# A change to a kernel

A Trainium2 kernel in raw Bass. Each change is traced through the code before it is run; then its result is given, and at the end why.

## The inputs

From the reference program:

~~~python
D_MODEL = 1024
BATCH = 1
SEQ = 1024
DEPTH = 1
DEC_BATCH = 8
DEC_SEQ = 1
PAST_LEN = 2048
PAGE_SIZE = 128
HEAD_DIM = 64
MIX_WIDTH = D_MODEL
N_HEADS_A = MIX_WIDTH // 2 // HEAD_DIM
N_HEADS_B = MIX_WIDTH // 2 // HEAD_DIM
N_KV_B = N_HEADS_B // 4
GQA_GROUP = N_HEADS_B // N_KV_B
A_PATTERNS = ((128, 1), (512, 4), (2048, 16))
A_WINDOW_MAX = 2048
B_WINDOW = 128
BLK = 128
D_FF = 2816
NUM_BUCKETS = 32
MAX_DISTANCE = 2048
N_HEADS_TOTAL = N_HEADS_A + N_HEADS_B
ALPHA = (2 * DEPTH) ** 0.25
BETA = (8 * DEPTH) ** -0.25
LN_EPS = 1e-5
NEG = -1e30
SCALE = HEAD_DIM ** -0.5
PROJ_COLS = 3 * N_HEADS_A * HEAD_DIM + N_HEADS_B * HEAD_DIM + 2 * N_KV_B * HEAD_DIM
kernel_name = "hymba_dilated_swa_sink_macaron_deepnorm_step"
~~~

The reference program's inputs, by name, type and shape:

~~~text
x_prompt: float32 [1, 1024, 1024]
x_sample: float32 [8, 1, 1024]
cache_a_k: float32 [1, 8, 2048, 8, 64]
cache_a_v: float32 [1, 8, 2048, 8, 64]
cache_b_k: float32 [1, 8, 128, 2, 64]
cache_b_v: float32 [1, 8, 128, 2, 64]
c_prompt: float32 [1, 1024]
c_sample: float32 [8, 1024]
rel_bias: float32 [32, 16]
w_ada: float32 [1, 1024, 9216]
b_ada: float32 [1, 9216]
ffn1_wg: float32 [1, 1024, 2816]
ffn1_wu: float32 [1, 1024, 2816]
ffn1_wd: float32 [1, 2816, 1024]
w_in: float32 [1, 1024, 2304]
w_out: float32 [1, 1024, 1024]
sinks: float32 [1, 8]
ffn2_wg: float32 [1, 1024, 2816]
ffn2_wu: float32 [1, 1024, 2816]
ffn2_wd: float32 [1, 2816, 1024]
ln_g: float32 [1, 3, 1024]
ln_b: float32 [1, 3, 1024]
~~~

## The kernel

This version passes the check below. Parts that the changes do not touch are left out, as marked.

~~~python
import math
from contextlib import ExitStack
import numpy as np
import concourse.bass as bass
from concourse import mybir
P = 128
D = 1024
KT = D // P
TP = 1024
NS = 8
T = TP + NS
TB = TP // P
NG = 3
TG = T // NG
# ... lines 15 to 17 left out
CH = FT // 2
# ... lines 19 to 25 stand in the diff
ALPHA = 2.0 ** 0.25
# ... lines 27 to 37 left out
    def at(self, name, shape, dtype, offset):
        size = 4 * int(np.prod(shape[1:]))
        assert offset % 32 == 0 and self.base + offset + size <= self.nc.sbuf_usable_end, (name, offset, size)
        return self.nc.alloc_sbuf_tensor_at(name, shape, dtype, offset=self.base + offset)
def up32(n):
    return (n + 31) // 32 * 32
class Numbers:
    def __init__(self, steps):
        self.of = {s: n + 1 for n, s in enumerate(steps)}
        self.total = len(self.of)
    def __getitem__(self, step):
        return self.of[step]
# ... lines 50 to 63 left out
def constants():
    hot = np.zeros((33, 4, EXT), np.float32)
    for kind, step in enumerate(STEPS_OF):
# ... lines 67 to 73 left out
    for j in range(EXTA):
        dist = TP - 1 - j
        times = sum(0 <= dist <= P * step and dist % step == 0 for step in STEPS_OF[:3])
        if times:
            joint[t5_bucket(np.array(dist)), j] = 8.0
            joint[32, j] = 8.0 * math.log(times)
# ... lines 80 to 87 stand in the diff
    with ctx:
        arena = Arena(nc)
        def sem(name):
            return ctx.enter_context(nc.semaphore(name))
        def dram(name, shape):
            return nc.dram_tensor(name, shape, F32, kind="Internal").ap()
        off = 0
        Y = arena.at("Y", [P, KT, T], F32, off); off += 4 * KT * T
        HOFF = off
        Hhi = arena.at("Hhi", [P, KT, T], F32R, off); off += 4 * KT * T
        Hlo = arena.at("Hlo", [P, KT, T], F32R, off); off += 4 * KT * T
        WOFF = off
        Whi, Wlo = [], []
        wbytes = 4 * KT * P
# ... lines 102 to 107 left out
        RAW = []
        for i in range(3):
            RAW.append(arena.at(f"RAW{i}", [P, KT, P], F32, off)); off += wbytes
        ident = arena.at("ident", [P, P], F32, off); off += 4 * P
# ... lines 112 to 124 left out
        BIG = off
        projT = arena.at("projT", [P, PT, T], F32, BIG)
        PROJ_END = BIG + up32(4 * PT * T)
# ... lines 128 to 140 left out
        ADA = []
# ... lines 142 to 163 left out
        psum = ctx.enter_context(nc.psum_tensor("psum", [P, 8, 512], F32))
        bank = [psum[:, i, :] for i in range(8)]
        MISC = 7
        def group(g):
            return slice(g * TG, (g + 1) * TG)
        def mm3(pe, out, whi, wlo, xhi, xlo, first, last):
            pe.matmul(out, whi, xhi, start=first, stop=False)
            pe.matmul(out, whi, xlo, start=False, stop=False)
            return pe.matmul(out, wlo, xhi, start=False, stop=last)
# ... lines 173 to 180 left out
        raw_in = [sem(f"raw_in{i}") for i in range(3)]
        out_stored = sem("out_stored")
# ... lines 183 to 203 left out
        W = {"ffn1": ffn[1].w, "proj": Stream("proj"), "wout": Stream("wout"), "ffn2": ffn[2].w}
# ... lines 205 to 213 left out
        proj_done, proj_evac = sem("proj_done"), sem("proj_evac")
# ... lines 215 to 217 left out
        ln_lo, ln_y, ln_small = (sem(x) for x in ("ln_lo", "ln_y", "ln_small"))
# ... lines 219 to 222 left out
            def at(self, g):
                return NG * self.i + g + 1
# ... lines 225 to 229 left out
        ln = {i: Norm(i) for i in (1, 2, 3)}
        MEAN_BANK, VAR_BANK = (0, 1, 2), (7, 6, 5)
        INPUT = {"ffn1": init, "proj": ln[1], "ffn2": ln[2]}
        block = ctx.enter_context(nc.Block())
# ... lines 234 to 239 left out
        def split_lo(pool, phase, slot, raw, q):
            pool.wait_ge(W[phase].hi, q + 1)
            pool.tensor_tensor(Wlo[slot][:, :, :], RAW[raw][:, :, :], Whi[slot][:, :, :].bitcast(F32),
                               ALU.subtract).then_inc(W[phase].ready, 1)
# ... lines 244 to 249 left out
        def ffn_fetch_chunk(sp, x, c, slots=range(6)):
# ... lines 251 to 423 left out
            def step(ins):
                prep_steps[0] += 1
                ins.then_inc(mod_prep, 1)
                dve.wait_ge(mod_prep, prep_steps[0])
# ... lines 428 to 477 left out
            def step(ins):
                small_steps[0] += 1
                ins.then_inc(ln_small, 1)
                dve.wait_ge(ln_small, small_steps[0])
# ... lines 482 to 585 left out
        def norm_pool(pool, n, split_after=None):
            for g in range(NG):
                for half in range(2):
                    ks = slice(4 * half, 4 * half + 4)
                    pool.wait_ge(ln_hi, n.half_at(g, half))
                    pool.tensor_tensor(Hlo[:, ks, group(g)], NT[g % 2][:, ks, :], Hhi[:, ks, group(g)].bitcast(F32),
                                       ALU.subtract).then_inc(ln_lo, 1)
                if split_after and g in split_after:
                    ffn_split_lo(pool, ffn[1], 0, split_after[g])
        win = io["w_in"][0].rearrange("(k p) n -> p k n", p=P)
        def pair_split_hi(act, phase, done, i, j):
# ... lines 597 to 632 stand in the diff
                sp.wait_ge(W["wout"].ready, 2 * i + j + 1)
                cols = bass.ds((2 * i + j) * P, P)
                sp.dma_start(RAW[j][:, 0:4, :], wout[0:4 * P, cols].rearrange("(k p) n -> p k n", p=P)).then_inc(raw_in[j], 16)
                for s in range(2):
                    rows = wout[(4 + 2 * s) * P:(6 + 2 * s) * P, cols].rearrange("(t p) n -> p t n", p=HD)
                    sp.dma_start(RAW[j][HD * s:HD * s + HD, 4:8, :], rows).then_inc(raw_in[j], 16)
        out_ready, out_pe, out_act = sem("out_ready"), sem("out_pe"), sem("out_act")
        out_slot = [sem(f"out_slot{i}") for i in range(4)]
        OUT_BANKS = ((3, 4), (0, 1))
# ... lines 642 to 666 left out
        VT = arena.at("VT", [P, TB, 10, HD], F32, o); o += 4 * TB * 10 * HD
        BIASA = arena.at("BIASA", [P, NH, TP], F32, o); o += 4 * NH * TP
        tail = o
# ... lines 670 to 674 left out
        U_NEG = arena.at("U_NEG", [P, 3, NH], F32, o); o += 96
# ... lines 676 to 681 left out
        PTB = [arena.at(f"PTB{i}", [P, 2, 2, 4, P], F32, WOFF + 8192 * i) for i in range(2)]
        PTA0 = arena.at("PTA0", [P, 2, 4, 512], F32, BIG + 4 * T * TVA)
# ... lines 684 to 694 stand in the diff
        s_done, s_read, exp_done = sem("s_done"), sem("s_read"), sem("exp_done")
        sink_sum, sink_exp, den_sum, rden_done, normed = (sem(x) for x in (
            "sink_sum", "sink_exp", "den_sum", "rden_done", "normed"))
        t_done, pv_done, o_evac_b, o_evac_a = sem("t_done"), sem("pv_done"), sem("o_evac_b"), sem("o_evac_a")
# ... lines 699 to 710 left out
            return [(e, list(range(4 * c, min(4 * c + 4, i + 1)))) for e in range(2) for c in range(steps(u))]
# ... lines 712 to 717 stand in the diff
            if u >= UNITS or st >= steps(u):
# ... lines 719 to 832 left out
        def turn_evac(eng, u, half):
            i = u % TB
            for n, (e, kbs) in enumerate(pieces(u)):
# ... lines 836 to 838 left out
                eng.wait_ge(t_done, p + 1)
                if is_b(u):
                    if u >= 2:
                        eng.wait_ge(pv_done, u - 1)
# ... lines 843 to 848 stand in the diff
                        eng.wait_ge(pv_done, TB)
                    if s and t == 0 and kbs[0] >= 4:
                        eng.wait_ge(s_read, 2 * STEP_AT[TB])
                    table = PTA0 if s == 0 else PTA1 if kbs[0] < 4 else PTA2
                    dst = table[:, e, 0:len(kbs), (i % 4) * P:(i % 4 + 1) * P]
                    src = bank[4 + p % 2][:, 0:len(kbs) * P].rearrange("p (k q) -> p k q", q=P)
                if p % 2:
                    eng.tensor_copy(dst, src).then_inc(t_evac[1], 1)
                else:
                    eng.activation(dst, src, ACT.Copy).then_inc(t_evac[0], 1)
        def values_pe(pe, u):
# ... lines 860 to 862 left out
            pe.wait_ge(t_evac[0], (PIECE_AT[u + 1] + 1) // 2)
# ... lines 864 to 872 stand in the diff
                    for e in range(2):
                        last = pe.matmul(out[HD * e:HD * e + HD, :], VT[:, i + 1 - nb + kb, NH + e, :],
                                         PTB[u % 2][:, kb, e, :, :].rearrange("p t q -> p (t q)"),
                                         start=(kb == 0), stop=(kb == nb - 1))
            else:
                t, s = u // TB - 1, i // 4
                for kb in range(4 * s + 4):
                    lo = max(0, kb - 4 * s) * P
# ... lines 881 to 885 left out
        def outs_act(act, u):
# ... lines 887 to 899 stand in the diff
                                      ACT.Copy)
            last.then_inc(mix_split_hi, 1)
        def attention_pe(pe):
            for u in range(2):
# ... lines 904 to 913 stand in the diff
                for st in range(2):
                    scores_dve(dve, u, st)
            recip_dve(dve, 0)
            for u in range(UNITS):
                scores_dve(dve, u + 2, 0)
                turn_evac(dve, u, 0)
                scores_dve(dve, u + 2, 1)
# ... lines 921 to 926 stand in the diff
                for e in range(2):
                    exp_act(act, u, e)
            for u in range(UNITS):
                for half in range(2):
                    turn_evac(act, u, half)
# ... lines 932 to 960 stand in the diff
                sp.dma_start(io["bk_prompt"][0, 0].rearrange("t h d -> t (h d)"), KST[3][:, 512:640]).then_inc(out_stored, 16)
# ... lines 962 to 980 stand in the diff
        SR = arena.at("SR", [ROWS, 4, P + 1], F32, o); o += up32(16 * (P + 1))
        SBIAS = arena.at("SBIAS", [ROWS, 4, P + 1], F32, o); o += up32(16 * (P + 1))
# ... lines 983 to 1000 stand in the diff
        samp_done, new_out, new_in = (sem(x) for x in ("samp_done", "new_out", "new_in"))
        q_spread, q_copied, prd_own = sem("q_spread"), sem("q_copied"), sem("prd_own")
        samp_in = [sem(f"samp_in{i}") for i in range(3)]
        sampv_in = [sem(f"sampv_in{i}") for i in range(3)]
        BY_DVE = (2, 5)
        samp_tables = sem("samp_tables")
        prd_done, red_done, sampv_done = sem("prd_done"), sem("red_done"), sem("sampv_done")
        def cache_rows(name, n, step):
            rows = io[name][0, n].rearrange("(p s) h d -> p s (h d)", s=step)
# ... lines 1010 to 1014 left out
        def keys_sp(sp, n):
            if n >= 3:
                sp.wait_ge(red_done, n - 2)
            samp_load(sp, "k", n, n % 3, samp_in[n % 3])
        def samp_values_sp(sp, n):
            if n < 3:
                sp.wait_ge(red_done, max(m for m in range(NS) if m % 3 == n) + 1)
            else:
# ... lines 1023 to 1029 stand in the diff
            sp.wait_ge(kv_turned, TB)
            sp.wait_ge(bias_out, 80)
            sp.dma_start(who[:, :], io["const_who"]).then_inc(samp_tables, 16)
            sp.dma_start(SV1[:, SINK], bass.AP(io["sinks"].tensor, 0, [[0, NS], [1, NH], [1, 1]])).then_inc(samp_tables, 16)
            for k in range(4):
                sp.dma_start(SBIAS[:, k, :], bass.AP(bias_heads.tensor, k * NH * EXT + P - 1,
                                                     [[0, NS], [EXT, NH], [1, P + 1]])).then_inc(samp_tables, 16)
        def samp_new_sp(sp):
            sp.wait_ge(samp_dve, samp_at["new"])
            sp.dma_start(new_rows.rearrange("a (n h) -> n a h", h=NH), SNEWT[:, :, :]).then_inc(new_out, 16)
            sp.wait_ge(new_out, 16)
            for a in range(2):
                sp.dma_start(SV1[:, 14 + a:15 + a], bass.AP(new_rows.tensor, a * ROWS, [[1, ROWS], [1, 1]])).then_inc(new_in, 16)
        def samp_products(eng, n):
# ... lines 1044 to 1046 left out
            if n >= 2:
                eng.wait_ge(red_done, n - 1)
# ... lines 1049 to 1051 left out
            for g in range(2):
                last = eng.tensor_tensor(PRDB[n % 2][:, 4 * g:4 * g + 4, :],
                                         QB[n % 2][:, :].rearrange("p (t s d) -> p s t d", s=2, d=HD)[:, g],
# ... lines 1055 to 1062 stand in the diff
                samp_products(dve, n)
                dve.wait_ge(prd_own, BY_DVE.index(n) + 1)
            else:
                dve.wait_ge(prd_done, n + 1 - sum(m < n for m in BY_DVE))
            dve.tensor_reduce(sT[:, 0:3, n, :], SK[n % 3][:, 0:1536].rearrange("p (s h d) -> p s h d", s=3, h=NH),
# ... lines 1068 to 1145 stand in the diff
            step("newc", dve.tensor_tensor(SR[:, 3, P:], SBIAS[:, 3, P:], SV1[:, 15:16], ALU.add))
            step("max_a", dve.tensor_reduce(SV1[:, 0:1], SR[:, 0:3, :].rearrange("p s k -> p (s k)"), AXX, ALU.max))
            step("max_b", dve.tensor_reduce(SV1[:, 1:2], SR[:, 3, :], AXX, ALU.max))
# ... lines 1149 to 1154 stand in the diff
            step("p_a", dve.tensor_scalar(SR[:, 0:3, :], SR[:, 0:3, :], SV1[:, 6:7], None, ALU.mult))
# ... lines 1156 to 1185 stand in the diff
            act.activation(flat, flat, ACT.Exp, bias=SV1[:, 2:3], scale=SCALE, accum_out=SV1[:, 4:5])
            act.activation(SR[:, 3, :], SR[:, 3, :], ACT.Exp, bias=SV1[:, 3:4], scale=SCALE, accum_out=SV1[:, 5:6])
            act.activation(SV1[:, EXPSINK], SV1[:, SINK], ACT.Exp, bias=SV1[:, 3:4]).then_inc(samp_act, 1)
        def out_half(eng, b, half):
            rows = P if b < TB else NS
            dst = OUTT[b % 4] if b < TB else OUTS
            eng.wait_ge(out_pe, b + 1)
            if 4 <= b < TB:
                eng.wait_ge(out_slot[b % 4], 16 * (b // 4))
            src = bank[OUT_BANKS[b % 2][half]][0:rows, :]
# ... lines 1196 to 1202 left out
        def _(sp):
# ... lines 1204 to 1245 left out
                ada_fetch(sp, 15, 8 + half, half)
# ... lines 1247 to 1276 stand in the diff
                wout_fetch(sp, i)
# ... lines 1278 to 1280 left out
            for b in range(TB):
                sp.wait_ge(out_ready, b + 1)
                sp.dma_start(io["y_prompt"][0, b * P:(b + 1) * P, :], OUTT[b % 4][:, :]).then_inc(out_slot[b % 4], 16)
# ... lines 1284 to 1289 left out
        def _(pool):
# ... lines 1291 to 1308 left out
            ffn_pool(pool, ffn[1], CH - 1, False)
# ... lines 1310 to 1319 stand in the diff
            for g in range(NG):
# ... lines 1321 to 1338 left out
        def _(act):
# ... lines 1340 to 1348 left out
            act.activation(Y[:, :, TP:], bank[6][:, 0:KT * NS].rearrange("p (k n) -> p k n", n=NS),
                           ACT.Copy).then_inc(setup_act, 1)
# ... lines 1351 to 1356 left out
            act.wait_ge(ffn[1].up_done, 6 * CH + 6)
# ... lines 1358 to 1374 stand in the diff
            mix_hi(act, 0)
# ... lines 1376 to 1393 left out
        def _(dve):
# ... lines 1395 to 1431 left out
            norm_dve(dve, ln[1])
# ... lines 1433 to 1440 stand in the diff
            samples_in(dve)
# ... lines 1442 to 1458 left out
        def _(pe):
# ... lines 1460 to 1502 left out
            ffn_pe(pe, ffn[1], 9)
# ... lines 1504 to 1524 stand in the diff
            norm_pe(pe, ln[2])
# ... lines 1526 to 1529 left out
            for b in range(TB + 1):
                cols = slice(b * P, (b + 1) * P) if b < TB else slice(TP, T)
                rows = P if b < TB else NS
# ... lines 1533 to 1539 left out
def kernel(**inputs):
# ... lines 1541 to 1545 left out
    arrays, io = {}, {}
# ... lines 1547 to 1549 left out
        io[name] = nc.dram_tensor(f"in_{name}", a.shape, _mybir.dt.from_np(a.dtype), kind="ExternalInput").ap()
    for name, shape in OUTPUTS:
        io[name] = nc.dram_tensor(f"out_{name}", shape, _mybir.dt.float32, kind="ExternalOutput").ap()
# ... lines 1553 to 1555 left out
~~~

## The check

Each version is built for the chip and then run in the instruction-level simulator with its race detector on. The run must end, and the outputs must be finite and agree with the reference within bounds. A version can fail by a data race, a semaphore race, a deadlock, NaN or inf, wrong values, a read of memory that it has not written, or a refusal by the build. The simulator fills memory that was never written with NaN and refuses most reads of bytes that still belong to an earlier tile.

## Change 1, to the kernel above

~~~diff
--- before.py
+++ after.py
@@ -19,7 +19,7 @@
 HD = 64
 NH = 8
 PT = 18
-TQA, TKA, TVA, TQB, TKB, TVB = 0, 4, 8, 12, 16, 17
+TQA, TQB, TKA, TKB, TVA, TVB = 0, 4, 8, 12, 13, 17
 MODS = 9
 MT = MODS * KT
 NC1 = 1 + NS
@@ -80,8 +80,9 @@
         else:
             joint[32, j] = 8.0 * NEG
     rows = np.arange(NS * NH)
-    who = np.concatenate([rows[:, None] // NH == np.arange(NS), rows[:, None] % NH == np.arange(NH),
-                          rows[:, None] % NH // 4 == np.arange(2)], 1).astype(np.float32)
+    own, none = rows[:, None] // NH == np.arange(NS), np.zeros((NS * NH, NS))
+    head = np.concatenate([rows[:, None] % NH == np.arange(NH), rows[:, None] % NH // 4 == np.arange(2)], 1)
+    who = np.block([[own, none, head], [none, own, head]]).astype(np.float32)
     return {"const_hot": hot, "const_joint": joint, "const_who": who}
 def build(nc, io):
     ctx = ExitStack()
@@ -597,36 +598,44 @@
             if done is not None:
                 act.wait_ge(done, NG * (2 * i + j) - NG)
             split_hi(act, phase, j, j, i)
+        def tile_pe(pe, phase, done, evac, i, j, h_numbers, h_sem):
+            pe.wait_ge(W[phase].ready, 2 * i + j + 3)
+            for g in range(NG):
+                pe.wait_ge(h_sem, h_numbers[g])
+                u = NG * j + g
+                pe.wait_ge(evac, 6 * i + u + 1)
+                for k in range(KT):
+                    last = mm3(pe, bank[u][:, 0:TG], Whi[j][:, k, :], Wlo[j][:, k, :],
+                               Hhi[:, k, group(g)], Hlo[:, k, group(g)], k == 0, k == KT - 1)
+                last.then_inc(done, 1)
         def pair_pe(pe, phase, done, evac, i, h_numbers, h_sem):
             for j in range(2):
-                pe.wait_ge(W[phase].ready, 2 * i + j + 3)
-                for g in range(NG):
-                    pe.wait_ge(h_sem, h_numbers[g])
-                    u = NG * j + g
-                    pe.wait_ge(evac, 6 * i + u + 1)
-                    for k in range(KT):
-                        last = mm3(pe, bank[u][:, 0:TG], Whi[j][:, k, :], Wlo[j][:, k, :],
-                                   Hhi[:, k, group(g)], Hlo[:, k, group(g)], k == 0, k == KT - 1)
-                    last.then_inc(done, 1)
-        def proj_fetch(sp, i):
-            for j in range(2):
-                sp.wait_ge(W["proj"].ready, 2 * i + j + 1)
-                for k in (0, 4):
-                    sp.dma_start(RAW[j][:, k:k + 4, :], win[:, k:k + 4, bass.ds((2 * i + j) * P, P)]).then_inc(raw_in[j], 16)
-        def query_b_fetch(sp, t):
-            q, raw = TQB + t, t % 2
+                tile_pe(pe, phase, done, evac, i, j, h_numbers, h_sem)
+        SOURCE = {TKB: 16, TVB: 17}
+        SOURCE.update({TQA + t: t for t in range(4)})
+        SOURCE.update({TKA + t: 4 + t for t in range(4)})
+        SOURCE.update({TVA + t: 8 + t for t in range(4)})
+        def tile_fetch(sp, q):
+            raw = q % 2
             sp.wait_ge(W["proj"].ready, q + 1)
-            for s in range(2):
-                col = TQB * P + (4 * s + t) * HD
-                sp.dma_start(RAW[raw][:, :, HD * s:HD * s + HD], win[:, :, col:col + HD]).then_inc(raw_in[raw], 16)
+            if TQB <= q < TQB + 4:
+                for s in range(2):
+                    col = 12 * P + (4 * s + q - TQB) * HD
+                    sp.dma_start(RAW[raw][:, :, HD * s:HD * s + HD], win[:, :, col:col + HD]).then_inc(raw_in[raw], 16)
+                return
+            for k in (0, 4):
+                sp.dma_start(RAW[raw][:, k:k + 4, :], win[:, k:k + 4, SOURCE[q] * P:SOURCE[q] * P + P]
+                             ).then_inc(raw_in[raw], 16)
+        def tile_act(act, i, j, more):
+            for g in range(NG):
+                act.wait_ge(proj_done, 6 * i + NG * j + g + 1)
+                act.activation(projT[:, bass.ds(2 * i + j, 1), group(g)], bank[NG * j + g][:, 0:TG],
+                               ACT.Copy).then_inc(proj_evac, 1)
+            if more:
+                pair_split_hi(act, "proj", proj_done, i + 1, j)
         def proj_act(act, i, more):
             for j in range(2):
-                for g in range(NG):
-                    act.wait_ge(proj_done, 6 * i + NG * j + g + 1)
-                    act.activation(projT[:, bass.ds(2 * i + j, 1), group(g)], bank[NG * j + g][:, 0:TG],
-                                   ACT.Copy).then_inc(proj_evac, 1)
-                if more:
-                    pair_split_hi(act, "proj", proj_done, i + 1, j)
+                tile_act(act, i, j, more)
         wout = io["w_out"][0]
         def wout_fetch(sp, i):
             for j in range(2):
@@ -684,11 +693,12 @@
         PTA1 = arena.at("PTA1", [P, 2, 4, 512], F32, WOFF)
         PTA2 = arena.at("PTA2", [P, 2, 4, 512], F32, BIG + 4 * T * TVB)
         KST = [arena.at(f"KST{i}", [P, 10 * HD], F32, PROJ_END + 2560 * i) for i in range(4)]
-        RS = arena.at("RS", [NS, PT * P], F32, WOFF)
         new_rows = dram("new_rows", (2, NS * NH))
+        y_rows = dram("y_rows", (P, KT * T))
+        y_saved, y_back = sem("y_saved"), sem("y_back")
         akp = io["ak_prompt"][0, 0].rearrange("t h d -> t (h d)")
         av_heads = io["av_prompt"][0, 0]
-        kv_turned, kv_evac = sem("kv_turned"), sem("kv_evac")
+        kv_turned, k_evac, v_evac = sem("kv_turned"), sem("k_evac"), sem("v_evac")
         k_stored = [sem(f"k_stored{i}") for i in range(4)]
         v_stored = sem("v_stored")
         bb_in, ba_in, nsink_set = sem("bb_in"), sem("ba_in"), sem("nsink_set")
@@ -712,6 +722,8 @@
         STEP_AT = [sum(steps(v) for v in range(u)) for u in range(UNITS + 1)]
         PIECE_AT = [sum(len(pieces(v)) for v in range(u)) for u in range(UNITS + 1)]
         GROUP_END = list(range(TB)) + [TB + TB * t + 4 * s + 3 for t in range(4) for s in range(2)]
+        def out_bank(w):
+            return 6 if w < TB else 6 + w % 2
         def slot(u, e):
             return SLOT[(2 * u + e) % 6]
         def scores_pe(pe, u, st):
@@ -843,6 +855,8 @@
                     dst, src = PTB[u % 2][:, kbs[0], e, :, :].rearrange("p t q -> p (t q)"), bank[4 + p % 2]
                 else:
                     t, s = u // TB - 1, i // 4
+                    if u == TB:
+                        eng.wait_ge(samp_done, 1)
                     if t:
                         eng.wait_ge(pv_done, TB + 2 * (t - 1) + s + 1)
                     elif s:
@@ -864,9 +878,11 @@
             pe.wait_ge(t_evac[1], PIECE_AT[u + 1] // 2)
             if w >= TB + 2:
                 pe.wait_ge(o_evac_a, w - TB - 1)
-            elif w >= 2:
-                pe.wait_ge(o_evac_b, w - 1)
-            out = bank[6 + w % 2]
+            elif w == TB + 1:
+                pe.wait_ge(samp_done, 1)
+            elif w:
+                pe.wait_ge(o_evac_b, w)
+            out = bank[out_bank(w)]
             if is_b(u):
                 nb = min(i, 1) + 1
                 for kb in range(nb):
@@ -887,13 +903,13 @@
             if u >= 0 and is_b(u):
                 act.wait_ge(pv_done, u + 1)
                 act.activation(projT[:, TQB:TQB + 4, u * P:(u + 1) * P],
-                               bank[6 + u % 2].rearrange("p (t q) -> p t q", q=P), ACT.Copy).then_inc(o_evac_b, 1)
+                               bank[out_bank(u)].rearrange("p (t q) -> p t q", q=P), ACT.Copy).then_inc(o_evac_b, 1)
         def outs_dve(dve, u):
             if u in GROUP_END and not is_b(u):
                 w = GROUP_END.index(u)
                 t, s = u // TB - 1, u % TB // 4
                 dve.wait_ge(pv_done, w + 1)
-                dve.tensor_copy(projT[:, TQA + t, s * 512:(s + 1) * 512], bank[6 + w % 2]).then_inc(o_evac_a, 1)
+                dve.tensor_copy(projT[:, TQA + t, s * 512:(s + 1) * 512], bank[out_bank(w)]).then_inc(o_evac_a, 1)
         def mix_hi(act, g):
             for half, tile in enumerate((TQA, TQB)):
                 last = act.activation(Hhi[:, 4 * half:4 * half + 4, group(g)], projT[:, tile:tile + 4, group(g)],
@@ -904,10 +920,16 @@
                 for st in range(2):
                     scores_pe(pe, u, st)
             for u in range(UNITS):
+                if u == 2:
+                    samp_rows_turn_pe(pe)
                 for half in range(2):
                     scores_pe(pe, u + 2, half)
                     turn_pe(pe, u, half)
+                    if u == 7 and half == 0:
+                        samp_out_pe(pe)
                 values_pe(pe, u - 1)
+                if 3 <= u < 6:
+                    samp_values_pe(pe, range(3 * u - 9, min(3 * u - 6, NS)))
             values_pe(pe, UNITS - 1)
         def attention_dve(dve):
             for u in range(2):
@@ -921,6 +943,8 @@
                 recip_dve(dve, u + 1)
                 turn_evac(dve, u, 1)
                 outs_dve(dve, u - 1)
+                if u in SAMPLE_STEPS:
+                    SAMPLE_STEPS[u](dve)
             outs_dve(dve, UNITS - 1)
         def attention_act(act):
             for u in range(2):
@@ -932,29 +956,36 @@
                 for e in range(2):
                     exp_act(act, u + 2, e)
                 outs_act(act, u - 1)
+                if u == 0:
+                    samp_act_run(act)
         def attention_pool(pool):
             for u in range(UNITS):
                 norm_unit_pool(pool, u)
         def kv_pe(pe, b):
-            if b:
-                pe.wait_ge(kv_evac, 2 * b)
+            if b == 1:
+                pe.wait_ge(samp_dve, samp_at["rows2"])
+            if b >= 2:
+                pe.wait_ge(k_evac, b - 1)
+                pe.wait_ge(v_evac, b - 1)
             for which, tiles in enumerate((list(range(TKA, TKA + 4)) + [TKB], list(range(TVA, TVA + 4)) + [TVB])):
                 for n, t in enumerate(tiles):
-                    last = pe.transpose(bank[2 * which + n // 4][:, (n % 4) * P:(n % 4 + 1) * P],
+                    last = pe.transpose(bank[4 * (b % 2) + 2 * which + n // 4][:, (n % 4) * P:(n % 4 + 1) * P],
                                         projT[:, t, b * P:(b + 1) * P], ident[:, :])
             last.then_inc(kv_turned, 1)
         def kv_act(act, b):
             act.wait_ge(kv_turned, b + 1)
             if b >= 4:
                 act.wait_ge(k_stored[b % 4], 16)
-            act.activation(KST[b % 4][:, 0:512], bank[0], ACT.Copy)
-            act.activation(KST[b % 4][:, 512:640], bank[1][:, 0:P], ACT.Copy).then_inc(kv_evac, 1)
+            act.activation(KST[b % 4][:, 0:512], bank[4 * (b % 2)], ACT.Copy)
+            act.activation(KST[b % 4][:, 512:640], bank[4 * (b % 2) + 1][:, 0:P], ACT.Copy).then_inc(k_evac, 1)
         def kv_dve(dve, b):
-            dve.wait_ge(kv_evac, 2 * b + 1)
-            dve.tensor_copy(VT[:, b, 0:NH, 0:HD], bank[2].rearrange("p (h a) -> p h a", a=HD))
-            dve.tensor_copy(VT[:, b, NH:, 0:HD], bank[3][:, 0:P].rearrange("p (h a) -> p h a", a=HD)).then_inc(kv_evac, 1)
+            dve.wait_ge(kv_turned, b + 1)
+            low, high = bank[4 * (b % 2) + 2], bank[4 * (b % 2) + 3]
+            dve.tensor_copy(VT[:, b, 0:NH, 0:HD], low.rearrange("p (h a) -> p h a", a=HD))
+            dve.tensor_copy(VT[:, b, NH:, 0:HD], high[:, 0:P].rearrange("p (h a) -> p h a", a=HD)).then_inc(v_evac, 1)
         def kv_sp(sp, b):
-            sp.wait_ge(kv_evac, 2 * b + 2)
+            sp.wait_ge(k_evac, b + 1)
+            sp.wait_ge(v_evac, b + 1)
             sp.dma_start(akp[b * P:(b + 1) * P, :], KST[b % 4][:, 0:512]).then_inc(k_stored[b % 4], 16)
             sp.dma_start(av_heads[b * P:(b + 1) * P, :, :], VT[:, b, 0:NH, 0:HD]).then_inc(v_stored, 16)
             if b == TB - 1:
@@ -962,19 +993,19 @@
                 sp.dma_start(io["bv_prompt"][0, 0], VT[:, b, NH:, 0:HD]).then_inc(out_stored, 16)
         def table_b_sp(sp):
             sp.wait_ge(bias_spread, 32)
+            sp.wait_ge(red_done, NS)
             sp.dma_start(BIASB[:, :, :], bass.AP(bias_rows.tensor, P - 1, [[NH * EXT - 1, P], [EXT, NH], [1, 2 * P]])).then_inc(bb_in, 16)
             sp.dma_start(sinkb[:, :], bass.AP(io["sinks"].tensor, 0, [[0, P], [1, NH]])).then_inc(bb_in, 16)
         def table_a_sp(sp):
             sp.dma_start(BIASA[:, :, :], bass.AP(joint_rows.tensor, P - 1, [[NH * EXTA - 1, P], [EXTA, NH], [1, TP]])).then_inc(ba_in, 16)
         KC = 3 * NH * HD + 2 * HD
-        SK = [arena.at("SK0", [P, KC], F32, WOFF + 4 * PT * P), arena.at("SK1", [P, KC], F32, WOFF + 4 * PT * P + 4 * KC),
-              arena.at("SK2", [P, KC], F32, tail)]
-        PRDB = [arena.at(f"PRDB{i}", [P, NH, HD], F32, tail + 4 * KC + 2048 * i) for i in range(2)]
-        assert tail + 4 * KC + 4096 + 2048 <= tail + 12 * TP + 512
-        o = WOFF + 4 * PT * P + 8 * KC
-        QA = [arena.at("QA0", [P, NH * HD], F32, o), arena.at("QA1", [P, NH * HD], F32, o + 4096)]
-        QB = [arena.at("QB0", [P, NH * HD], F32, o + 2048), arena.at("QB1", [P, NH * HD], F32, tail + 4 * KC + 4096)]
-        assert o + 6144 <= WOFF + 7 * wbytes
+        SK = [arena.at(f"SK{i}", [P, KC], F32, 4 * KC * i) for i in range(3)]
+        RS = arena.at("RS", [NS, PT * P], F32, 12 * KC)
+        assert 12 * KC + 4 * PT * P <= 4 * KT * T
+        PRDB = [arena.at(f"PRDB{i}", [P, NH, HD], F32, WOFF + 4 * wbytes + 2 * wbytes + 2048 * i) for i in range(2)]
+        o = PROJ_END + 10240
+        QA = [arena.at(f"QA{i}", [P, NH * HD], F32, o + 4096 * i) for i in range(2)]
+        QB = [arena.at(f"QB{i}", [P, NH * HD], F32, o + 4096 * i + 2048) for i in range(2)]
         ROWS = NS * NH
         sT = arena.at("sT", [P, 4, NS, NH], F32, SILUOFF)
         o = BIG + 4 * T * TVA
@@ -983,18 +1014,17 @@
         SV1 = arena.at("SV1", [ROWS, 64], F32, o); o += 256
         NEW = arena.at("NEW", [NS, 2, NH, HD], F32, o); o += 4 * 2 * NH * HD
         SNEWT = arena.at("SNEWT", [NS, 2, NH], F32, o); o += 4 * 2 * NH
-        MA = arena.at("MA", [ROWS, NH, HD], F32, o); o += 4 * NH * HD
-        MB = arena.at("MB", [ROWS, NH, HD], F32, o); o += 4 * NH * HD
+        MAB = arena.at("MAB", [P, NH, HD], F32, o); o += 4 * NH * HD
         assert o <= BIG + 4 * T * (TVA + 4)
         o = PROJ_END
         PZ = arena.at("PZ", [P, NS, 4, ROWS], F32, o); o += 4 * NS * 4 * ROWS
         PN = arena.at("PN", [NS, 2, ROWS], F32, o); o += 8 * ROWS
         assert o <= PROJ_END + 10592
         o = BIG + 4 * T * TVB
-        OBG = arena.at("OBG", [ROWS, 2, HD], F32, o)
-        OBS = arena.at("OBS", [ROWS, HD], F32, o + 512)
+        OBG = arena.at("OBG", [P, 2, HD], F32, o)
+        OBS = arena.at("OBS", [P, HD], F32, o + 512)
         DN = arena.at("DN", [ROWS, 2, NS], F32, o + 768)
-        who = arena.at("who", [ROWS, NS + NH + 2], F32, o + 832)
+        who = arena.at("who", [P, 2 * NS + NH + 2], F32, o + 832)
         MAX_, NEGM, DEN, RDEN = (slice(2 * i, 2 * i + 2) for i in range(4))
         SINK, SINK8, EXPSINK = (slice(i, i + 1) for i in (11, 12, 13))
         samp_pe, samp_act, samp_dve = sem("samp_pe"), sem("samp_act"), sem("samp_dve")
@@ -1023,7 +1053,7 @@
                 sp.wait_ge(sampv_done, n - 2)
             samp_load(sp, "v", n, n % 3, sampv_in[n % 3])
         def samp_outs_sp(sp):
-            sp.wait_ge(samp_dve, samp_at["rows"])
+            sp.wait_ge(samp_dve, samp_at["rows2"])
             for name, t, w in (("ak_sample", TKA, 4), ("av_sample", TVA, 4), ("bk_sample", TKB, 1), ("bv_sample", TVB, 1)):
                 sp.dma_start(io[name][0].rearrange("n t h d -> (n t) (h d)"), RS[:, t * P:(t + w) * P]).then_inc(out_stored, 16)
         def samp_tables_sp(sp):
@@ -1055,8 +1085,11 @@
                                          k[:, g:g + 1, :].to_broadcast([P, 4, HD]), ALU.mult)
             last.then_inc(prd_own if n in BY_DVE else prd_done, 1)
         def samp_prod_pool(pool):
-            for n in range(NS):
-                if n not in BY_DVE:
+            for q in range(8, PT + 1):
+                if q < PT:
+                    split_lo(pool, "proj", q % 2, q % 2, q)
+                n = q - 11
+                if 0 <= n < NS and n not in BY_DVE:
                     samp_products(pool, n)
         def samp_sum_dve(dve, n):
             if n in BY_DVE:
@@ -1068,78 +1101,98 @@
                               AXX, ALU.add)
             dve.tensor_reduce(sT[:, 3, n, :], PRDB[n % 2][:, :, :], AXX, ALU.add).then_inc(red_done, 1)
         def spread_pe(pe, n):
-            if n >= 2:
-                pe.wait_ge(q_copied, n - 1)
+            if n:
+                pe.wait_ge(q_copied, n)
+            else:
+                pe.wait_ge(samp_dve, samp_at["rows1"])
             one = ident[0:NS, n:n + 1].to_broadcast([NS, P])
-            pe.matmul(bank[4 + 2 * (n % 2)], one, RS[:, TQA * P:(TQA + 4) * P], start=True, stop=True)
-            pe.matmul(bank[5 + 2 * (n % 2)], one, RS[:, TQB * P:(TQB + 4) * P], start=True, stop=True).then_inc(q_spread, 1)
+            pe.matmul(bank[6], one, RS[:, TQA * P:(TQA + 4) * P], start=True, stop=True)
+            pe.matmul(bank[7], one, RS[:, TQB * P:(TQB + 4) * P], start=True, stop=True).then_inc(q_spread, 1)
         def spread_act(act, n):
             act.wait_ge(q_spread, n + 1)
             if n >= 2:
                 act.wait_ge(red_done, n - 1)
-            act.activation(QA[n % 2][:, :], bank[4 + 2 * (n % 2)], ACT.Copy)
-            act.activation(QB[n % 2][:, :], bank[5 + 2 * (n % 2)], ACT.Copy).then_inc(q_copied, 1)
-        def samp_rows_pe(pe):
-            for t in range(PT):
-                last = pe.transpose(bank[t // 4][0:NS, (t % 4) * P:(t % 4 + 1) * P], projT[:, t, TP:], ident[:, :])
+            act.activation(QA[n % 2][:, :], bank[6], ACT.Copy)
+            act.activation(QB[n % 2][:, :], bank[7], ACT.Copy).then_inc(q_copied, 1)
+        ROW_BANKS = {t: (6 + (t % 8) // 4 if t < 16 else 5, t % 4 * P) for t in range(PT)}
+        def samp_rows_pe(pe, tiles):
+            pe.wait_ge(proj_evac, NG * (tiles[-1] + 1) + 6)
+            for t in tiles:
+                at, col = ROW_BANKS[t]
+                last = pe.transpose(bank[at][0:NS, col:col + P], projT[:, t, TP:], ident[:, :])
             last.then_inc(samp_pe, 1)
-        def samp_pe_run(pe):
+        def samp_scores_pe(pe):
             pe.wait_ge(red_done, NS)
             for s in range(4):
-                last = pe.transpose(bank[0][0:ROWS, s * P:(s + 1) * P], sT[:, s, :, :].rearrange("p n h -> p (n h)"), ident[:, :])
+                last = pe.transpose(bank[7][0:ROWS, s * P:(s + 1) * P], sT[:, s, :, :].rearrange("p n h -> p (n h)"), ident[:, :])
             last.then_inc(samp_pe, 1)
+        def samp_rows_turn_pe(pe):
             pe.wait_ge(samp_dve, samp_at["d"])
             for s in range(4):
-                pe.transpose(bank[1][:, s * ROWS:(s + 1) * ROWS], SR[:, s, 0:P], ident[0:ROWS, 0:ROWS])
+                pe.transpose(bank[7][:, s * ROWS:(s + 1) * ROWS], SR[:, s, 0:P], ident[0:ROWS, 0:ROWS])
             for a in range(2):
-                last = pe.transpose(bank[2][0:NS, a * ROWS:(a + 1) * ROWS], DN[:, a, :], ident[0:ROWS, 0:ROWS])
+                last = pe.transpose(bank[7][0:NS, (4 + a) * ROWS:(5 + a) * ROWS], DN[:, a, :], ident[0:ROWS, 0:ROWS])
             last.then_inc(samp_pe, 1)
-            pe.wait_ge(samp_dve, samp_at["pz"])
-            oa, ob = bank[3][0:ROWS, :], bank[4][0:ROWS, 0:2 * HD]
-            for n in range(NS):
+        def samp_values_pe(pe, samples):
+            if samples[0] == 0:
+                pe.wait_ge(samp_dve, samp_at["pz"])
+            oa, ob = bank[7][0:ROWS, :], bank[7][ROWS:, 0:2 * HD]
+            for n in samples:
                 slot = n % 3
                 pe.wait_ge(sampv_in[slot], 64 * (n // 3 + 1))
                 for s in range(3):
                     pe.matmul(oa, PZ[:, n, s, :], SK[slot][:, s * 512:(s + 1) * 512], start=(n == 0 and s == 0), stop=False)
                 pe.matmul(ob, PZ[:, n, 3, :], SK[slot][:, 1536:], start=(n == 0), stop=False).then_inc(sampv_done, 1)
-            pe.matmul(oa, PN[:, 0, :], RS[:, TVA * P:(TVA + 4) * P], start=False, stop=True)
-            pe.matmul(ob, PN[:, 1, :], RS[:, TVB * P:(TVB + 1) * P], start=False, stop=True).then_inc(samp_pe, 1)
+            if samples[-1] == NS - 1:
+                pe.matmul(oa, PN[:, 0, :], RS[:, TVA * P:(TVA + 4) * P], start=False, stop=True)
+                pe.matmul(ob, PN[:, 1, :], RS[:, TVB * P:(TVB + 1) * P], start=False, stop=True).then_inc(samp_pe, 1)
+        def samp_out_pe(pe):
             pe.wait_ge(samp_dve, samp_at["mb"])
-            for t in range(KT):
-                src = (MA if t < 4 else MB)[:, 2 * (t % 4):2 * (t % 4) + 2, :].rearrange("p h d -> p (h d)")
-                last = pe.matmul(bank[5][:, t * NS:(t + 1) * NS], src, who[:, 0:NS], start=True, stop=True)
+            for t in range(4):
+                src = MAB[:, 2 * t:2 * t + 2, :].rearrange("p h d -> p (h d)")
+                last = pe.matmul(bank[7][:, t * 2 * NS:(t + 1) * 2 * NS], src, who[:, 0:2 * NS], start=True, stop=True)
             last.then_inc(samp_pe, 1)
-        samp_at = Numbers(["rows", "new_mul", "new", "pz0", "bias", "newc", "max_a", "max_b", "sink8", "max_bs", "negm",
+        samp_at = Numbers(["rows1", "rows2", "new_mul", "new", "pz0", "bias", "newc", "max_a", "max_b", "sink8", "max_bs", "negm",
                            "den", "rden", "p_a", "p_b", "pnew_a", "pnew_b", "d_a", "d", "pz", "ma", "obg", "obs", "mb",
                            "out"])
-        def samp_dve_run(dve):
+        def samp_step(dve, name, ins):
+            ins.then_inc(samp_dve, 1)
+            dve.wait_ge(samp_dve, samp_at[name])
+        def samp_keys_dve(dve):
+            dve.wait_ge(samp_pe, 1)
+            for k in range(2):
+                last = dve.tensor_copy(RS[:, k * 512:(k + 1) * 512], bank[6 + k][0:NS, :])
+            samp_step(dve, "rows1", last)
+            for n in range(NS):
+                samp_sum_dve(dve, n)
+            dve.wait_ge(samp_pe, 2)
+            for k in range(2):
+                dve.tensor_copy(RS[:, (2 + k) * 512:(3 + k) * 512], bank[6 + k][0:NS, :])
+            samp_step(dve, "rows2", dve.tensor_copy(RS[:, 4 * 512:], bank[5][0:NS, 0:2 * P]))
+            for b in range(TB):
+                kv_dve(dve, b)
+        def samp_new_dve(dve):
             def step(name, ins):
-                ins.then_inc(samp_dve, 1)
-                dve.wait_ge(samp_dve, samp_at[name])
-            dve.wait_ge(samp_pe, 1)
-            for k in range(5):
-                w = 512 if k < 4 else 256
-                last = dve.tensor_copy(RS[:, k * 512:k * 512 + w], bank[k][0:NS, 0:w])
-            step("rows", last)
-            for n in range(NS):
-                kv_dve(dve, n)
-                samp_sum_dve(dve, n)
+                samp_step(dve, name, ins)
             dve.wait_ge(kv_turned, TB)
             heads = RS[:, :].rearrange("p (h d) -> p h d", d=HD)
-            dve.tensor_tensor(NEW[:, 0, :, :], heads[:, 0:8, :], heads[:, 8:16, :], ALU.mult)
+            dve.tensor_tensor(NEW[:, 0, :, :], heads[:, 0:8, :], heads[:, 2 * TKA:2 * TKA + 8, :], ALU.mult)
             for g in range(2):
                 last = dve.tensor_tensor(NEW[:, 1, 4 * g:4 * g + 4, :],
-                                         heads[:, 24:32, :].rearrange("p (t s) d -> p s t d", s=2)[:, g],
-                                         heads[:, 32 + g:33 + g, :].to_broadcast([NS, 4, HD]), ALU.mult)
+                                         heads[:, 2 * TQB:2 * TQB + 8, :].rearrange("p (t s) d -> p s t d", s=2)[:, g],
+                                         heads[:, 2 * TKB + g:2 * TKB + g + 1, :].to_broadcast([NS, 4, HD]), ALU.mult)
             step("new_mul", last)
             step("new", dve.tensor_reduce(SNEWT[:, :, :], NEW[:, :, :, :], AXX, ALU.add))
             for b in range(4):
                 dve.wait_ge(k_stored[b], 32)
             dve.wait_ge(out_stored, 16 * 6)
             step("pz0", dve.memset(PZ[:, :, :, :], 0.0))
-            dve.wait_ge(samp_pe, 2)
+        def samp_max_dve(dve):
+            def step(name, ins):
+                samp_step(dve, name, ins)
+            dve.wait_ge(samp_pe, 3)
             dve.wait_ge(samp_tables, 16 * 6)
-            step("bias", dve.tensor_tensor(SR[:, :, 0:P], bank[0][0:ROWS, :].rearrange("p (s k) -> p s k", s=4),
+            step("bias", dve.tensor_tensor(SR[:, :, 0:P], bank[7][0:ROWS, :].rearrange("p (s k) -> p s k", s=4),
                                            SBIAS[:, :, 0:P], ALU.add))
             dve.wait_ge(new_in, 32)
             dve.tensor_tensor(SR[:, 0:3, P:], SBIAS[:, 0:3, P:], SV1[:, 14:15].unsqueeze(1).to_broadcast([ROWS, 3, 1]), ALU.add)
@@ -1149,6 +1202,9 @@
             step("sink8", dve.tensor_scalar(SV1[:, SINK8], SV1[:, SINK], 1.0 / SCALE, None, ALU.mult))
             step("max_bs", dve.tensor_tensor(SV1[:, 1:2], SV1[:, 1:2], SV1[:, SINK8], ALU.max))
             step("negm", dve.tensor_scalar(SV1[:, NEGM], SV1[:, MAX_], -SCALE, None, ALU.mult))
+        def samp_prob_dve(dve):
+            def step(name, ins):
+                samp_step(dve, name, ins)
             dve.wait_ge(samp_act, 1)
             step("den", dve.tensor_tensor(SV1[:, 5:6], SV1[:, 5:6], SV1[:, EXPSINK], ALU.add))
             step("rden", dve.reciprocal(SV1[:, RDEN], SV1[:, DEN]))
@@ -1156,30 +1212,36 @@
             step("p_b", dve.tensor_scalar(SR[:, 3, :], SR[:, 3, :], SV1[:, 7:8], None, ALU.mult))
             step("pnew_a", dve.tensor_reduce(SV1[:, 8:9], SR[:, 0:3, P], AXX, ALU.add))
             step("pnew_b", dve.tensor_copy(SV1[:, 9:10], SR[:, 3, P:]))
-            step("d_a", dve.tensor_scalar(DN[:, 0, :], who[:, 0:NS], SV1[:, 8:9], None, ALU.mult))
-            step("d", dve.tensor_scalar(DN[:, 1, :], who[:, 0:NS], SV1[:, 9:10], None, ALU.mult))
-            dve.wait_ge(samp_pe, 3)
+            step("d_a", dve.tensor_scalar(DN[:, 0, :], who[0:ROWS, 0:NS], SV1[:, 8:9], None, ALU.mult))
+            step("d", dve.tensor_scalar(DN[:, 1, :], who[0:ROWS, 0:NS], SV1[:, 9:10], None, ALU.mult))
+        def samp_spread_dve(dve):
+            dve.wait_ge(samp_pe, 4)
             pz = PZ[:, :, :, :]
             diag = bass.AP(pz.tensor, pz.offset, [list(pz.ap[0]), [4 * ROWS + NH, NS], [ROWS, 4], [1, NH]])
-            dve.tensor_copy(diag, bank[1][:, 0:4 * ROWS].rearrange("p (s n h) -> p n s h", s=4, h=NH))
-            step("pz", dve.tensor_copy(PN[:, :, :], bank[2][0:NS, 0:2 * ROWS].rearrange("p (a r) -> p a r", a=2)))
-            dve.wait_ge(samp_pe, 4)
-            own = who[:, NS:NS + NH].unsqueeze(2).to_broadcast([ROWS, NH, HD])
-            step("ma", dve.tensor_tensor(MA[:, :, :], bank[3][0:ROWS, :].rearrange("p (h d) -> p h d", d=HD), own, ALU.mult))
-            step("obg", dve.tensor_tensor(OBG[:, :, :], bank[4][0:ROWS, 0:2 * HD].rearrange("p (g d) -> p g d", g=2),
-                                          who[:, NS + NH:].unsqueeze(2).to_broadcast([ROWS, 2, HD]), ALU.mult))
-            step("obs", dve.tensor_tensor(OBS[:, :], OBG[:, 0, :], OBG[:, 1, :], ALU.add))
+            dve.tensor_copy(diag, bank[7][:, 0:4 * ROWS].rearrange("p (s n h) -> p n s h", s=4, h=NH))
+            samp_step(dve, "pz", dve.tensor_copy(PN[:, :, :], bank[7][0:NS, 4 * ROWS:6 * ROWS].rearrange("p (a r) -> p a r", a=2)))
+        def samp_pick_dve(dve):
+            def step(name, ins):
+                samp_step(dve, name, ins)
+            dve.wait_ge(samp_pe, 5)
+            own = who[0:ROWS, 2 * NS:2 * NS + NH].unsqueeze(2).to_broadcast([ROWS, NH, HD])
+            step("ma", dve.tensor_tensor(MAB[0:ROWS, :, :], bank[7][0:ROWS, :].rearrange("p (h d) -> p h d", d=HD), own, ALU.mult))
+            step("obg", dve.tensor_tensor(OBG[ROWS:, :, :], bank[7][ROWS:, 0:2 * HD].rearrange("p (g d) -> p g d", g=2),
+                                          who[ROWS:, 2 * NS + NH:].unsqueeze(2).to_broadcast([ROWS, 2, HD]), ALU.mult))
+            step("obs", dve.tensor_tensor(OBS[ROWS:, :], OBG[ROWS:, 0, :], OBG[ROWS:, 1, :], ALU.add))
             for g in range(2):
-                last = dve.tensor_tensor(MB[:, :, :].rearrange("p (t s) d -> p s t d", s=2)[:, g],
-                                         OBS[:, :].unsqueeze(1).to_broadcast([ROWS, 4, HD]),
-                                         who[:, NS + 4 * g:NS + 4 * g + 4].unsqueeze(2).to_broadcast([ROWS, 4, HD]),
+                last = dve.tensor_tensor(MAB[ROWS:, :, :].rearrange("p (t s) d -> p s t d", s=2)[:, g],
+                                         OBS[ROWS:, :].unsqueeze(1).to_broadcast([ROWS, 4, HD]),
+                                         who[ROWS:, 2 * NS + 4 * g:2 * NS + 4 * g + 4].unsqueeze(2).to_broadcast([ROWS, 4, HD]),
                                          ALU.mult)
             step("mb", last)
-            dve.wait_ge(samp_pe, 5)
-            o5 = bank[5][:, 0:KT * NS].rearrange("p (t n) -> p t n", n=NS)
-            dve.tensor_copy(projT[:, TQA:TQA + 4, TP:], o5[:, 0:4, :])
-            step("out", dve.tensor_copy(projT[:, TQB:TQB + 4, TP:], o5[:, 4:8, :]))
+        def samp_out_dve(dve):
+            dve.wait_ge(samp_pe, 6)
+            o5 = bank[7][:, 0:KT * NS].rearrange("p (t n) -> p t n", n=NS)
+            dve.tensor_copy(projT[:, TQA:TQA + 4, TP:], o5[:, 0:8:2, :])
+            samp_step(dve, "out", dve.tensor_copy(projT[:, TQB:TQB + 4, TP:], o5[:, 1:8:2, :]))
             dve.sem_inc(samp_done, 1)
+        SAMPLE_STEPS = {0: samp_max_dve, 1: samp_prob_dve, 2: samp_spread_dve, 6: samp_pick_dve, 7: samp_out_dve}
         def samp_act_run(act):
             act.wait_ge(samp_dve, samp_at["negm"])
             flat = SR[:, 0:3, :].rearrange("p s k -> p (s k)")
@@ -1247,30 +1309,38 @@
             with sp.Fori(9, CH) as c:
                 ffn_fetch_chunk(sp, ffn[1], c)
             after_phase(sp, "proj")
-            with sp.Fori(0, TQB // 2) as i:
-                proj_fetch(sp, i)
-            for t in range(4):
-                query_b_fetch(sp, t)
-            proj_fetch(sp, PT // 2 - 1)
+            for q in range(6):
+                tile_fetch(sp, q)
+            sp.wait_ge(ln_y, ln[1].at(NG - 1))
+            sp.dma_start(y_rows, Y[:, :, :].rearrange("p k t -> p (k t)")).then_inc(y_saved, 16)
+            for q in range(6, 8):
+                tile_fetch(sp, q)
+            sp.wait_ge(y_saved, 16)
+            for n in range(3):
+                keys_sp(sp, n)
+            for q in range(8, 14):
+                tile_fetch(sp, q)
+            for n in range(3, NS):
+                keys_sp(sp, n)
+                if n + 11 < PT:
+                    tile_fetch(sp, n + 11)
             sp.wait_ge(proj_done, NG * PT)
             sp.wait_ge(W["proj"].ready, PIECES["proj"] + 2)
-            for n in range(3):
-                keys_sp(sp, n)
+            table_b_sp(sp)
             samp_outs_sp(sp)
             for b in range(TB):
                 kv_sp(sp, b)
-                if b + 3 < NS:
-                    keys_sp(sp, b + 3)
-            table_b_sp(sp)
+            for n in range(3):
+                samp_values_sp(sp, n)
             samp_tables_sp(sp)
-            samp_values_sp(sp, 2)
             samp_new_sp(sp)
-            samp_values_sp(sp, 0)
-            samp_values_sp(sp, 1)
             table_a_sp(sp)
             for n in range(3, NS):
                 samp_values_sp(sp, n)
             sp.wait_ge(v_stored, 16 * TB)
+            sp.wait_ge(samp_pe, 5)
+            sp.wait_ge(out_stored, 16 * 6)
+            sp.dma_start(Y[:, :, :].rearrange("p k t -> p (k t)"), y_rows).then_inc(y_back, 16)
             after_phase(sp, "wout")
             sp.wait_ge(t_done, PIECE_AT[UNITS])
             with sp.Fori(0, KT // 2) as i:
@@ -1310,10 +1380,9 @@
             for j in range(2):
                 split_lo(pool, "proj", j, j, j)
             norm_pool(pool, ln[1])
-            with pool.Fori(1, PT // 2) as i:
+            with pool.Fori(1, 4) as i:
                 for j in range(2):
                     split_lo(pool, "proj", j, j, 2 * i + j)
-            pool.wait_ge(proj_done, NG * PT)
             samp_prod_pool(pool)
             attention_pool(pool)
             split_lo(pool, "wout", 0, 0, 0)
@@ -1358,17 +1427,15 @@
             for j in range(2):
                 pair_split_hi(act, "proj", None, 0, j)
             norm_act(act, ln[1])
-            with act.Fori(0, PT // 2 - 1) as i:
+            with act.Fori(0, 3) as i:
                 proj_act(act, i, True)
-            proj_act(act, PT // 2 - 1, False)
             act.wait_ge(ln_y, ln[1].at(NG - 1))
-            for n in range(2):
-                spread_act(act, n)
+            for t in range(6, PT):
+                tile_act(act, t // 2, t % 2, t + 2 < PT)
+                if 9 <= t < 9 + NS:
+                    spread_act(act, t - 9)
             for b in range(TB):
                 kv_act(act, b)
-                if b + 2 < NS:
-                    spread_act(act, b + 2)
-            samp_act_run(act)
             attention_act(act)
             act.wait_ge(o_evac_a, TB)
             pair_split_hi(act, "wout", None, 0, 0)
@@ -1433,8 +1500,10 @@
             for g in range(NG):
                 norm_y(dve, ln[1], g)
             dve.wait_ge(ln_y, ln[1].at(NG - 1))
-            samp_dve_run(dve)
+            samp_keys_dve(dve)
+            samp_new_dve(dve)
             attention_dve(dve)
+            dve.wait_ge(y_back, 16)
             with dve.Fori(0, KT // 2) as i:
                 wout_dve(dve, i)
             dve.wait_ge(wout_evac, NG * KT + 6)
@@ -1504,21 +1573,21 @@
             ffn_pe(pe, ffn[1], CH - 1, norm=ln[1])
             norm_pe(pe, ln[1])
             lo = [ln[1].half_at(g, 1) for g in range(NG)]
-            with pe.Fori(0, PT // 2) as i:
+            with pe.Fori(0, 4) as i:
                 pair_pe(pe, "proj", proj_done, proj_evac, i, lo, ln_lo)
-            pe.wait_ge(proj_evac, NG * PT + 6)
-            samp_rows_pe(pe)
-            pe.wait_ge(samp_dve, samp_at["rows"])
-            for n in range(2):
-                spread_pe(pe, n)
+            for t in range(8, PT):
+                tile_pe(pe, "proj", proj_done, proj_evac, t // 2, t % 2, lo, ln_lo)
+                if t == 8:
+                    samp_rows_pe(pe, range(8))
+                if 9 <= t < 9 + NS:
+                    spread_pe(pe, t - 9)
+            pe.wait_ge(q_copied, NS)
+            samp_rows_pe(pe, range(8, PT))
             for b in range(TB):
                 kv_pe(pe, b)
-                if b + 2 < NS:
-                    spread_pe(pe, b + 2)
-            pe.wait_ge(kv_evac, 2 * TB)
-            pe.wait_ge(q_copied, NS)
-            samp_pe_run(pe)
-            pe.wait_ge(samp_done, 1)
+            pe.wait_ge(k_evac, TB)
+            pe.wait_ge(v_evac, TB)
+            samp_scores_pe(pe)
             attention_pe(pe)
             with pe.Fori(0, KT // 2) as i:
                 pair_pe(pe, "wout", wout_done, wout_evac, i, MIX_READY, mix_split)
~~~

### Trace

**Step 1. Hunks.**
- The tile order becomes TQA 0, TQB 4, TKA 8, TKB 12, TVA 13, TVB 17. `who` grows to 128×26.
- Projection fetch, matmul and evacuation become per tile, through `SOURCE`.
- `RS` and `SK0..2` move onto Y's bytes, with `y_rows`, `y_saved` and `y_back`. `kv_evac` splits into `k_evac` and `v_evac`.
- `out_bank` is 6 for w<8. Bank 7 serves samples during attention.
- `turn_evac` and `values_pe` wait on `samp_done`; sample steps are spread over attention units.
- `kv_pe` alternates banks 0-3 and 4-7. `table_b_sp` moves earlier with a `red_done` wait.
- PRDB, QA and QB move. MA and MB merge into `MAB`.
- Key products run inside the projection on Pool, with spreads on banks 6 and 7.

**Step 2. Weights.** `SOURCE` gives K 4..7, V 8..11, KB 16 and VB 17. B queries use column `12 * P + (4 * s + q - TQB) * HD`. This is the old file order. Each tile still raises `raw_in` by 32. `NEW` reads heads 16..23 for K, 8..15 for B queries and 24+g for KB, matching 2·TKA, 2·TQB and 2·TKB.

**Step 3. Y's bytes.** KC = 1664. SK occupies 0..19968 and RS ends at 29184, within 33024. Can `samp_keys_dve` write RS while the save still reads Y? DVE names no `y_saved`. It waits for `samp_pe` 1, which PE raises after tile 8. Tile 8 needs `ready` 11, so Pool's split 8, so ScalarE's hi split, so the fetch of tile 8. SP issues that fetch only after `sp.wait_ge(y_saved, 16)`. The chain orders it. Key loads sit behind the same wait, and the save itself waits for the last `ln_y`.

**Step 4. Restoration.** SP waits `samp_pe` 5, so value matmuls on SK and RS have finished; `out_stored` 96 is four sample stores plus two prompt stores, so the RS stores have finished too. `dve.wait_ge(y_back, 16)` precedes `wout_dve`.

**Step 5. Could the projection interlock deadlock?** Key 3 waits `red_done` 1. Sample 0's product is at q=11 on Pool, needing tile 11 (fetched in 8..13) and `q_copied` 1 from ScalarE at t=9. Tile 14 follows key 3. Middle: key 6 needs `red_done` 4, thus sample 3's product at q=14, and tile 14 is already fetched. Last: key 7 needs `red_done` 5, sample 4 at q=15, with tile 15 fetched after key 4. Pool's q=18 trip does only product 7. ScalarE evacuates tile t and splits t+2 before its spread; at t=16 spread 7 needs `red_done` 6, DVE's own sample 5. PE's tile 10 needs split 10, which precedes every product. No cycle.

**Step 6. Projection banks.** Tiles use 0..5. At t=8 rows go to 6 and 7 after `proj_evac` 30. Spread 0 waits `rows1`, and spread n waits `q_copied` n. The second row turn follows `q_copied` 8 and `proj_evac` 60, which frees bank 5 as well. RS receives tiles 0..7, then 8..15, then 16 and 17 from bank 5.

**Step 7. kv banks.** b=0 writes 0..3, all evacuated. b=1 writes 4..7 after `rows2`. b=2 waits `k_evac` and `v_evac` 1, which frees b=0's banks; b=7 waits 6, freeing b=5. `samp_scores_pe` on bank 7 follows both counts at 8.

**Step 8. Moved scratch.** PRDB lies at WOFF+6·4096, one RAW-sized slot; old layout bounds imply RAW2, while the projection uses only RAW 0 and 1. QA/QB occupy PROJ_END+10240..18432, clear of KST. The first spread follows `act.wait_ge(ln_y, ...)`. Does the region fit and is it idle? Lines 112 to 140 and 642 onward are left out, so the total cannot be formed; the old tail bound equals the H area's end if VT begins at HOFF (20480+32768+12800 = 66048), which puts VT and BIASA away from it. VT writes follow `kv_turned`, hence all projection reads of H. The BIASB load follows `proj_done` and `red_done` 8.

**Step 9. Bank 7 in attention.** Steps in order:
- u=0 DVE reads scores and emits `negm`; ScalarE takes it at the end of its trip 0.
- u=1 DVE reaches `d`.
- PE at u=2 turns rows, and DVE at u=2 copies them to PZ and PN.
- PE at u=3, 4, 5 multiplies samples 0-2, 3-5, 6-7.
- DVE at u=6 picks, PE at u=7 multiplies after half 0, and DVE at u=7 copies out.

Each waits on work from an earlier place in the other queues. `samp_pe` counts 1..6 and the `samp_at` names both follow this order.

**Step 10. Two accumulations in one bank.** `oa` covers partitions 0-63 and `ob` 64-127, with interleaved `start` at n=0. The Trainium skill's PSUM page says a first matmul clears the bank only on written quadrants, and groups in different quadrants are independent. They do not disturb each other. `samp_out_pe` starts four disjoint column groups with nothing accumulating.

**Step 11. Output bank handover.** w=1..7 on bank 6 wait `o_evac_b` w, the previous evacuation. w=8 waits 8. w=9 takes bank 7 behind `samp_done`; w=10 waits `o_evac_a` 1, w=8's evacuation. At u, ScalarE's evacuation of u-2 is on trip u-1, before anything needing values(u-1), so no cycle forms.

**Step 12. Merged output.** MAB rows 0-63 hold A and 64-127 hold B. `who` columns 0-7 select upper rows, 8-15 lower, so output columns alternate A and B per tile; `o5[:, 0:8:2]` and `1:8:2` take them. B heads land as (t s), the projected pairing. Operands starting at partition 64 agree in quadrant, satisfying the VectorE page's rule on two SBUF inputs, and only one input is PSUM. All 128 rows of MAB are written before `mb`.

**Step 13. Sample scratch against PTA0.** The scratch is 10624 bytes inside four V tiles. Loads wait `kv_turned` 8. PTA0's first write at u=8 waits `samp_done`, by each evacuating engine. PZ's memset waits all `k_stored` at 32. Every `samp_tables` count is six DMAs, 96.

**Step 14. Weighing.** No fault was followed to a failure. The riskiest new access is RS written over Y during its save, closed through SP's `y_saved` wait before tile 8's fetch. Remaining doubt lies in the unseen tenants and limit behind QA/QB. The forecast is a pass.

Verdict before the run: it passes the check (chance of passing: 77 in 100).

### Result

The version passed the check. It also gave the right result on a Trainium2 chip.

## Why change 1 passed

A near version failed with a data race:

~~~text
PsumBankConflict: PSUM bank conflict (core 0): PE WRITE(psum) and the earlier PE WRITE(psum) both use PSUM bank 7, partitions 0-31, and nothing orders them: the earlier instruction is PE instruction #6721 and engine PE is only synchronized with PE instructions through #6703. PSUM collision: two Tensor Engine matmuls from different row tiles (stationary operands at SBUF partitions 0 and 64, tiling mode 64x128) write the same PSUM bank quadrant (partitions 0-127 and 0-127) without ordering. The PE array runs different row tiles of one tiling mode concurrently; on trn2 this is NRT error 1004 (PSUM_COLLISION) at 4 or more fp32 columns per matmul and silently wrong sums at 1-2 columns.
[cut]
~~~

From that version to this one (the hunks that bear on the fault; 3 others are left out):

~~~diff
--- before.py
+++ after.py
@@ -81,6 +81,7 @@
             joint[32, j] = 8.0 * NEG
     rows = np.arange(NS * NH)
-    who = np.concatenate([rows[:, None] // NH == np.arange(NS), rows[:, None] % NH == np.arange(NH),
-                          rows[:, None] % NH // 4 == np.arange(2)], 1).astype(np.float32)
+    own, none = rows[:, None] // NH == np.arange(NS), np.zeros((NS * NH, NS))
+    head = np.concatenate([rows[:, None] % NH == np.arange(NH), rows[:, None] % NH // 4 == np.arange(2)], 1)
+    who = np.block([[own, none, head], [none, own, head]]).astype(np.float32)
     return {"const_hot": hot, "const_joint": joint, "const_who": who}
 def build(nc, io):
@@ -1014,6 +1015,5 @@
         NEW = arena.at("NEW", [NS, 2, NH, HD], F32, o); o += 4 * 2 * NH * HD
         SNEWT = arena.at("SNEWT", [NS, 2, NH], F32, o); o += 4 * 2 * NH
-        MA = arena.at("MA", [ROWS, NH, HD], F32, o); o += 4 * NH * HD
-        MB = arena.at("MB", [P, NH, HD], F32, o); o += 4 * NH * HD
+        MAB = arena.at("MAB", [P, NH, HD], F32, o); o += 4 * NH * HD
         assert o <= BIG + 4 * T * (TVA + 4)
         o = PROJ_END
@@ -1150,8 +1149,7 @@
         def samp_out_pe(pe):
             pe.wait_ge(samp_dve, samp_at["mb"])
-            for t in range(KT):
-                rows = slice(0, ROWS) if t < 4 else slice(ROWS, P)
-                src = (MA[:, :, :] if t < 4 else MB[rows, :, :])[:, 2 * (t % 4):2 * (t % 4) + 2, :].rearrange("p h d -> p (h d)")
-                last = pe.matmul(bank[7][:, t * NS:(t + 1) * NS], src, who[rows, 0:NS], start=True, stop=True)
+            for t in range(4):
+                src = MAB[:, 2 * t:2 * t + 2, :].rearrange("p h d -> p (h d)")
+                last = pe.matmul(bank[7][:, t * 2 * NS:(t + 1) * 2 * NS], src, who[:, 0:2 * NS], start=True, stop=True)
             last.then_inc(samp_pe, 1)
         samp_at = Numbers(["rows1", "rows2", "new_mul", "new", "pz0", "bias", "newc", "max_a", "max_b", "sink8", "max_bs", "negm",
@@ -1227,13 +1225,13 @@
                 samp_step(dve, name, ins)
             dve.wait_ge(samp_pe, 5)
-            own = who[0:ROWS, NS:NS + NH].unsqueeze(2).to_broadcast([ROWS, NH, HD])
-            step("ma", dve.tensor_tensor(MA[:, :, :], bank[7][0:ROWS, :].rearrange("p (h d) -> p h d", d=HD), own, ALU.mult))
+            own = who[0:ROWS, 2 * NS:2 * NS + NH].unsqueeze(2).to_broadcast([ROWS, NH, HD])
+            step("ma", dve.tensor_tensor(MAB[0:ROWS, :, :], bank[7][0:ROWS, :].rearrange("p (h d) -> p h d", d=HD), own, ALU.mult))
             step("obg", dve.tensor_tensor(OBG[ROWS:, :, :], bank[7][ROWS:, 0:2 * HD].rearrange("p (g d) -> p g d", g=2),
-                                          who[ROWS:, NS + NH:].unsqueeze(2).to_broadcast([ROWS, 2, HD]), ALU.mult))
+                                          who[ROWS:, 2 * NS + NH:].unsqueeze(2).to_broadcast([ROWS, 2, HD]), ALU.mult))
             step("obs", dve.tensor_tensor(OBS[ROWS:, :], OBG[ROWS:, 0, :], OBG[ROWS:, 1, :], ALU.add))
             for g in range(2):
-                last = dve.tensor_tensor(MB[ROWS:, :, :].rearrange("p (t s) d -> p s t d", s=2)[:, g],
+                last = dve.tensor_tensor(MAB[ROWS:, :, :].rearrange("p (t s) d -> p s t d", s=2)[:, g],
                                          OBS[ROWS:, :].unsqueeze(1).to_broadcast([ROWS, 4, HD]),
-                                         who[ROWS:, NS + 4 * g:NS + 4 * g + 4].unsqueeze(2).to_broadcast([ROWS, 4, HD]),
+                                         who[ROWS:, 2 * NS + 4 * g:2 * NS + 4 * g + 4].unsqueeze(2).to_broadcast([ROWS, 4, HD]),
                                          ALU.mult)
             step("mb", last)
@@ -1241,6 +1239,6 @@
             dve.wait_ge(samp_pe, 6)
             o5 = bank[7][:, 0:KT * NS].rearrange("p (t n) -> p t n", n=NS)
-            dve.tensor_copy(projT[:, TQA:TQA + 4, TP:], o5[:, 0:4, :])
-            samp_step(dve, "out", dve.tensor_copy(projT[:, TQB:TQB + 4, TP:], o5[:, 4:8, :]))
+            dve.tensor_copy(projT[:, TQA:TQA + 4, TP:], o5[:, 0:8:2, :])
+            samp_step(dve, "out", dve.tensor_copy(projT[:, TQB:TQB + 4, TP:], o5[:, 1:8:2, :]))
             dve.sem_inc(samp_done, 1)
         SAMPLE_STEPS = {0: samp_max_dve, 1: samp_prob_dve, 2: samp_spread_dve, 6: samp_pick_dve, 7: samp_out_dve}
~~~

The place most likely to break is `samp_out_pe`. The sample B result now sits on partitions 64-127, because `ob` is `bank[7][ROWS:, 0:2 * HD]`, while A sits on 0-63.

The near version multiplied the halves separately: `slice(0, ROWS) if t < 4 else slice(ROWS, P)`. Its stationary operands started at partitions 0 and 64, and both groups wrote all 128 partitions of bank 7 in disjoint columns, 8 per matmul. The message names exactly those starts, bank 7 and tiling mode 64x128. It gives no source line, so the pair is likely one matmul with t < 4 and one with t >= 4.

At 8 columns the message gives error 1004 on trn2; no chip run of the near version is shown.

Here `src = MAB[:, 2 * t:2 * t + 2, :]` contracts over all 128 rows, so all four matmuls use the full array height. `np.block([[own, none, head], [none, own, head]])` keeps the halves apart by zeros, giving 16 output columns per matmul, and `o5[:, 0:8:2, :]` and `o5[:, 1:8:2, :]` separate A from B. In the earlier passing kernel `MA` and `MB` were both `[ROWS, NH, HD]` tensors, so both operands started at partition 0.

The trace in hindsight. The forecast was right. Step 12 came nearest to the deciding place: it shows that the upper and lower halves are selected by `who` columns and that all 128 rows of `MAB` are written. Neither it nor step 10 asks whether matmuls into bank 7 start at different row partitions; step 10 covers only clearing by quadrant and "four disjoint column groups", and disjoint columns would not have saved the near version. So the closest risk was passed over rather than closed. Step 8 rested partly on left-out lines for RAW2 and for the limit behind QA/QB; the pass settles that doubt for this build.

To carry over. When a change moves half of a matmul's operands to another start partition, check whether unordered matmuls from different row tiles write the same PSUM bank quadrant; separate columns are not enough.
